# A change to a kernel

A Trainium2 kernel in raw Bass. Each change is traced through the code before it is run; then its result is given, and at the end why.

## The inputs

From the reference program:

~~~python
D_MODEL = 1024
BATCH = 1
SEQ = 256
DEPTH = 2
HEAD_DIM = 64
EPS = 1e-6
SWA_Q_HEADS = 8
SWA_KV_HEADS = 2
SWA_GROUP = SWA_Q_HEADS // SWA_KV_HEADS
WINDOW = 128
BLOCK = 128
SWA_WIDTH = SWA_Q_HEADS * HEAD_DIM
KV_WIDTH = SWA_KV_HEADS * HEAD_DIM
SSM_WIDTH = D_MODEL // 2
SSM_GROUP_CH = 16
SSM_GROUPS = SSM_WIDTH // SSM_GROUP_CH
SSM_STATE = 64
DT_MIN = 0.001
DT_MAX = 0.1
EVEN_IN = SWA_WIDTH + 2 * KV_WIDTH + SSM_WIDTH
EVEN_MIX = SWA_WIDTH + SSM_WIDTH
SB_HEADS = D_MODEL // HEAD_DIM
SB_WIDTH = SB_HEADS * HEAD_DIM
SB_BLOCK = 128
D_FF = -(-8 * D_MODEL // (3 * 256)) * 256
N_EVEN = (DEPTH + 1) // 2
N_ODD = DEPTH // 2
DEPTH_2 = 1
GLA_HEADS = 4
GLA_DK = 64
GLA_DV = 128
GLA_LOWRANK = 16
GLA_TAU = 16.0
GLA_CHUNK = 64
MOBA_HEADS = 8
MOBA_DH = 64
MOBA_BLOCK = 256
MOBA_TOPK = 3
MOBA_QCHUNK = 128
REL_BUCKETS = 32
REL_MAX_DIST = 128
MEM_LEN = 256
MEM_HEADS = 4
MEM_DH = 128
N_GROUPS = 4
EXPERTS_PER_GROUP = 8
N_EXPERTS = N_GROUPS * EXPERTS_PER_GROUP
def setup_inputs(seed=0):
    out = dict(first_inputs(seed))
    for name, value in second_inputs(seed + 1).items():
        if name != "x":
            out[name + "_2"] = value
    return out
def setup_inputs(seed=0):
    import zlib
    import numpy as np
    out = dict(_drawn_inputs(seed))
    spreads = {}
    factors = {'even_norm': 3.682,
     'q_norm': 5.761,
     'k_norm': 8.0,
     'sinks': 4.31,
     'ssm_a_re': 56.502,
     'ssm_c_im': 2.692,
     'ssm_b_glu': 8.0,
     'odd_norm': 2.729,
     'g_mem_2': 8.0,
     'g_mix_2': 3.109,
     'b_alpha_2': 3.601,
     'g_gla_head_2': 3.69,
     'g_cross_2': 8.0,
     'b_router_group_2': 28.896,
     'b_router_expert_2': 57.288,
     'g_final_2': 8.057,
     'g_moe_2': 8.0,
     'w_router_group_2': 2.77,
     'w_router_expert_2': 2.835}
    for name, (base, spread) in spreads.items():
        noise = np.random.default_rng([zlib.crc32(name.encode()), seed]).standard_normal(out[name].shape)
        drawn = base * np.exp(spread * noise) if base else spread * noise
        out[name] = __import__('jax').numpy.asarray(drawn.astype(out[name].dtype))
    for name, factor in factors.items():
        out[name] = (out[name] * factor).astype(out[name].dtype)
    return out
~~~

## The kernel

This version passes the check below. Parts that the changes do not touch are left out, as marked.

~~~python
from contextlib import ExitStack
import math
import numpy as np
import concourse.bass as bass
from concourse import mybir
F32 = mybir.dt.float32
F32R = mybir.dt.float32r
I32 = mybir.dt.int32
U32 = mybir.dt.uint32
ALU = mybir.AluOpType
ACT = mybir.ActivationFunctionType
AX = mybir.AxisListType
P = 128
T = 256
D = 1024
KT = D // P
# ... lines 17 to 19 left out
STATES, GROUP_CH = 64, 16
STATE_TILES = 16
CHUNK = 4
CHUNKS = T // CHUNK
# ... lines 24 to 31 left out
SLABS = 12
RING = 6
HI_SLABS = 4
PIECE = 2048
UNIT = 256
FFN_UNITS = D_FF // UNIT
# ... lines 38 to 51 left out
FIRST_PIECE = {}
# ... lines 53 to 61 left out
EXPERT_FREE = [None if slab == 7 else FIRST_PIECE["c_q"] + 2 if slab == 6 else FIRST_PIECE["mem_v"] + 2 if slab >= 8 else
               max(k for k in range(FIRST_PIECE["moe"]) if k % RING == slab) + 1 for slab in EXPERT_SLAB]
VA = ["v", "a"]
# ... lines 65 to 72 stand in the diff
                ("sb1_pt", VA * 4), ("sb1_o", VA)]
             + [("norm3", ["v"] * 4), ("norm4", ["v"] * 4),
                ("g_q", ["a"]), ("g_k", ["a"]), ("g_v", ["a"] * 2), ("g_r", ["a"] * 2), ("g_alr", ["v"]),
# ... lines 76 to 89 left out
ROW_NORM = {0: 0, 1: 8, 2: 16, 3: 24, 4: 32, 6: 40, 7: 48, 5: 56}
ROW_LOADS, MISC_LOADS = 17, 9
RESIDUAL_NO = {"even_out": 0, "ffn0": 1, "odd_out": 2, "ffn1": 3, "mix_out": 4, "c_out": 5, "moe": 6}
ROW_D, ROW_BGLU, ROW_BALPHA, ROW_QN, ROW_KN, ROW_ARE, ROW_AIM, ROWS = 64, 68, 72, 74, 75, 76, 92, 108
ROW_MOE, COLS = ROWS, ROWS + KT
# ... lines 95 to 106 left out
        self.engine, self.sem, self.count = engine, sem, 0
    def mark(self, instruction):
        self.count += 1
        instruction.then_inc(self.sem, 1)
        return self.count
    def done(self, instruction):
        self.engine.wait_ge(self.sem, self.mark(instruction))
def build(nc, a, out):
    with ExitStack() as ctx:
        def sb(name, shape, dt=F32):
            return ctx.enter_context(nc.sbuf_tensor(name, shape, dt))
# ... lines 118 to 121 left out
        def sem(name):
            return ctx.enter_context(nc.semaphore(name))
        ring_byte = next_byte()
        ring = sb("ring", [P, SLABS, PIECE])
        X = sb("X", [P, 2, D])
        XN = sb("XN", [P, 2, D])
        HT_byte = next_byte()
        HT = sb("HT", [P, KT, T])
        MT = sb("MT", [P, KT, T])
        ident = sb("ident", [P, P])
        cols = sb("cols", [P, COLS])
# ... lines 133 to 148 left out
        sm = sb("sm", [P, 160])
        ssm = sb("ssm", [P, 24, 16])
        ARENA = 16900
        arena_byte = next_byte()
        arena = sb("arena", [P, ARENA])
# ... lines 154 to 164 left out
        scr = at(8192, 16, T)
        uT = at(14848, 4, T)
        qkv = at(13312, 2, 768)
        W1T = at(0, 2, STATE_TILES, P)
        W2 = [arena[:, 4096 + 2560 * i:6656 + 2560 * i].rearrange("p (t d c) -> p t d c", d=CHUNK + 1, c=32) for i in range(2)]
        W3 = at(9216, STATE_TILES, P)
        Ec, Es = at(11264, STATE_TILES, CHUNKS), at(12288, STATE_TILES, CHUNKS)
        U4 = at(15872, STATE_TILES, CHUNKS)
        W1n = [ring[:, RING + i, :].rearrange("p (t j c) -> p t j c", j=CHUNK, c=32) for i in range(2)]
        braw = MT[:, 0:2, :]
        craw = MT[:, 2:4, :].rearrange("p a (b c) -> p a b c", c=STATES)
        Cc = [MT[:, 2 + i, :].rearrange("p (t c) -> p t c", c=GROUP_CH) for i in range(2)]
        zC = [MT[:, 4 + 2 * i:6 + 2 * i, :].rearrange("p a (b c) -> p (a b) c", c=P) for i in range(2)]
        decay = MT[:, 4:8, :].rearrange("p a (b c) -> p (a b) c", c=CHUNKS)
        parity = sm[:, 97:99]
        yT = XN[:, 0, :].rearrange("p (a b) -> p a b", a=4)
        G = [XN[:, i, :].rearrange("p (t c) -> p t c", c=CHUNKS) for i in range(2)]
        swa = ring[:, SLABS - 4:SLABS, :].rearrange("p a b -> p (a b)")
        S0, PT0 = (swa[:, 3072 * i:3072 * (i + 1)].rearrange("p (a b) -> p a b", a=8) for i in range(2))
        kdup = swa[:, 6144:6656].rearrange("p (a b c) -> p a b c", a=2, b=2)
        swa_qT = swa[:, 6656:7680].rearrange("p (a b) -> p a b", a=4)
        swa_kT = swa[:, 7680:8192].rearrange("p (a b) -> p a b", a=2)
# ... lines 187 to 192 stand in the diff
        oq, ok, ov = at(0, 8, T), at(2048, 8, T), at(4096, 2, D)
        S1, A1, R1 = at(6144, 8, 384), at(9216, 8, 384), at(12288, 8, 384)
        g_q, g_k, g_v, g_r = at(0, 2, T), at(512, 2, T), at(1024, 2, 512), at(2048, 2, 512)
# ... lines 196 to 227 left out
        ps = ctx.enter_context(nc.psum_tensor("ps", [P, 8, 512], F32))
        bias_dram = nc.dram_tensor("bias_rows", (8, P, 384), F32, kind="Internal").ap()
        loaded = [sem(f"slot{i}_loaded") for i in range(RING)]
# ... lines 231 to 233 left out
        x_loaded, mem_loaded = [sem("x_loaded_0"), sem("x_loaded_1")], sem("mem_loaded")
        rows_loaded, ssm_loaded, misc_loaded = sem("rows_loaded"), sem("ssm_loaded"), sem("misc_loaded")
# ... lines 236 to 240 left out
        ident_ready, consts_ready = sem("ident_ready"), sem("consts_ready")
        bank_full = sem("bank_full")
        emptied = {"v": sem("vector_emptied"), "a": sem("scalar_emptied")}
# ... lines 244 to 249 left out
        s_decay = sem("ssm_decay_ready")
        s_ops, s_pow, s_zc, s_cc = (sem("ssm_operands_zeroed"), sem("ssm_powers_ready"), sem("ssm_c_spread"),
                                    sem("ssm_c_turned"))
        s_w1 = {"v": sem("input_weights_re"), "g": sem("input_weights_im")}
        s_w2 = {"v": sem("output_weights_re"), "g": sem("output_weights_im")}
# ... lines 255 to 260 stand in the diff
        swa_qn = sem("swa_qk_normed")
        scored, expd, probs = sem("scores_ready"), sem("exp_ready"), sem("probs_ready")
# ... lines 263 to 282 left out
        v_order, a_order, g_order = sem("vector_order"), sem("scalar_order"), sem("gpsimd_order")
        def full_count(name, i):
            return TILE_NO[(name, i)] + 1
# ... lines 286 to 290 left out
        def open_tile(pe, name, i):
            n = TILE_NO[(name, i)]
            if n >= 4:
                pe.wait_ge(emptied[TILE_WHO[n - 4]], TILE_WHO[:n - 3].count(TILE_WHO[n - 4]))
            return bank(name, i)
        def full_tile(eng, name, i):
            eng.wait_ge(bank_full, full_count(name, i))
            return bank(name, i)
        def wait_emptied(eng, name, i):
            who, n = emptied_count(name, i)
            eng.wait_ge(emptied[who], n)
        def wait_all_emptied(eng, name):
            n = TILE_COUNT[name]
            for i in range(max(0, n - 2), n):
                wait_emptied(eng, name, i)
        def over_teams(eng, first, team, lower=None, peel=False):
# ... lines 307 to 326 left out
        def _(sp):
# ... lines 328 to 461 left out
            for tb in range(2):
                sp.wait_ge(fin, tb + 1)
                sp.dma_start(out[0, tb * P:(tb + 1) * P, :], XN[:, tb, :]).then_inc(out_stored, 16)
            sp.wait_ge(out_stored, 32)
        @block.gpsimd
        def _(pool):
            o = Order(pool, g_order)
            o.done(pool.memset(ident[:, :], 0.0))
            pool.affine_select(out=ident[:, :], in_=ident[:, :], compare_op=ALU.not_equal, fill=1.0, base=0,
                               pattern=[[-1, P]], channel_multiplier=1).then_inc(ident_ready, 1)
# ... lines 472 to 486 left out
            o.done(pool.affine_select(out=causal[:, :], in_=causal[:, :], compare_op=ALU.is_ge, fill=0, base=0,
                                      pattern=[[1, P]], channel_multiplier=-1))
            pool.memset(causal[0:GLA_CHUNK, GLA_CHUNK:P], 0)
            for c in (T - 1, 383):
# ... lines 491 to 505 stand in the diff
            pool.wait_ge(g_order, c)
            pool.nop().then_inc(s_ops, 1)
            pool.wait_ge(g_order, o.count)
            pool.nop().then_inc(s_ops, 1)
# ... lines 510 to 516 left out
            pool.wait_ge(g_order, o.count)
            for g in range(2):
                n, c = slice(64 * g, 64 * g + 64), slice(16 * g, 16 * g + 16)
# ... lines 520 to 525 stand in the diff
            pool.wait_ge(g_order, o.count)
            for g in range(2):
                n, c = slice(64 * g, 64 * g + 64), slice(16 * g, 16 * g + 16)
# ... lines 529 to 539 stand in the diff
            o.done(pool.memset(bias_row[:, 383:384], NEG))
            pool.dma_start(bias_dram, bias_row[:, :].unsqueeze(1).to_broadcast([8, P, 384])).then_inc(bias_stored, 16)
            hd = qkv[:, :, 0:640].rearrange("p b (h d) -> p b h d", d=64)
# ... lines 543 to 552 left out
            pool.nop().then_inc(swa_qn, 1)
            pool.dma_start(moe_gain, a["g_moe_2"][0].rearrange("(p k) -> p k", k=KT)).then_inc(moe_gain_loaded, 16)
            pool.wait_ge(bias_stored, 16)
            pool.wait_ge(bank_full, full_count("norm4", 3))
# ... lines 557 to 560 left out
            pool.wait_ge(bank_full, full_count("g_oT", 1))
# ... lines 562 to 567 left out
            pool.iota(slot_no, [[0, TEAM], [1, SLOTS]], base=0, channel_multiplier=0,
                      allow_small_or_imprecise_dtypes=True).then_inc(moe_consts, 1)
            pool.dma_start(gfin, a["g_final_2"].partition_broadcast(P)).then_inc(gfin_loaded, 16)
        @block.scalar
        def _(act):
# ... lines 573 to 579 left out
            def norm_sq(n, src):
                for tb in range(2):
# ... lines 582 to 587 left out
                    act.activation(XN[:, tb, :], src[:, tb, :], ACT.Square, scale=1.0 / 32,
                                   accum_out=ms[:, 2 * n + tb:2 * n + tb + 1]).then_inc(mean_sq, 1)
            def norm_columns(n, dst=HT):
                for i in (1, 3):
                    b = full_tile(act, f"norm{n}", i)
                    for kk in range(2):
                        kt = 2 * i + kk
                        ins = act.activation(dst[:, kt, :], b[:, kk * T:(kk + 1) * T], ACT.Copy,
                                             scale=cols[:, ROW_NORM[n] + kt:ROW_NORM[n] + kt + 1])
                    ins.then_inc(emptied["a"], 1)
            def empty(name, i, dst, rearr=None, scale=1.0, n=512):
                b = full_tile(act, name, i)[:, 0:n]
                if rearr:
                    b = b.rearrange("p (a b) -> p a b", a=rearr)
                act.activation(dst, b, ACT.Copy, scale=scale).then_inc(emptied["a"], 1)
            def softmax_exp(name, S, heads, spans, scale=1.0):
                act.wait_ge(scored, ATT[name] + 1)
                for k, (c0, c1) in enumerate(spans):
                    for h in range(heads):
                        i = k * heads + h
                        ins = act.activation(S[:, h, c0:c1], S[:, h, c0:c1], ACT.Exp, bias=sm[:, 16 + i:17 + i],
                                             scale=scale, accum_out=sm[:, 32 + i:33 + i])
# ... lines 610 to 613 left out
            def norm_columns_split(n, hi=HT_hi):
                for i in (1, 3):
                    b = full_tile(act, f"norm{n}", i)
                    for kk in range(2):
                        kt = 2 * i + kk
                        ins = act.activation(hi[:, kt, :], b[:, kk * T:(kk + 1) * T], ACT.Copy,
                                             scale=cols[:, ROW_NORM[n] + kt:ROW_NORM[n] + kt + 1])
                    ins.then_inc(ht_hi, 1)
            def piece_hi_part(name, n, it=None):
# ... lines 623 to 625 left out
                act.wait_ge(loaded[k % RING], turn if it is None else it * (16 * LOOP_PIECES // RING) + turn)
# ... lines 627 to 629 left out
                act.activation(piece_hi[:, h % HI_SLABS, :], ring[:, k % RING, :], ACT.Copy).then_inc(hi_made, 1)
            def glu(layer):
                base = layer * FFN_UNITS
                def unit(u, pieces, it=None):
                    act.wait_ge(gu_full, base + u + 1 if it is None else it * 4 + (base + u + 1))
                    act.activation(GE[:, u % 2, :], ps[:, 2 * (u % 2), :], ACT.Exp, scale=-1.0).then_inc(gate_exp, 1)
# ... lines 636 to 645 left out
            act.activation(dt_rows.rearrange("j (g n) -> j g n", g=2), log_dt.unsqueeze(2).to_broadcast([16, 2, STATES]),
                           ACT.Exp).then_inc(s_dt, 1)
            act.wait_ge(s_th, 1)
            act.activation(ssm[:, 9, :], ssm[:, 3, :], ACT.Exp, scale=float(CHUNK))
            act.activation(ssm[:, 4, :], ssm[:, 3, :], ACT.Exp).then_inc(s_decay, 1)
# ... lines 651 to 672 stand in the diff
                for j in range(CHUNK):
                    o.mark(act.activation(W3.rearrange("p (i r) c -> p r i c", r=4)[32 * j:32 * j + 32, r, :, 32 * j:P],
                                          b[32 * r:32 * r + 32, :, 0:P - 32 * j], ACT.Copy))
# ... lines 676 to 701 stand in the diff
            act.wait_ge(s_bneg, 1)
            for i in range(2):
                b = full_tile(act, "glu", i)
                for f in range(2):
                    ins = act.activation(scr[:, 8 + 2 * i + f, :], b[:, f * T:(f + 1) * T], ACT.Exp, scale=-1.0,
                                         bias=ssm[:, 20, 2 * i + f:2 * i + f + 1])
                ins.then_inc(emptied["a"], 1)
# ... lines 709 to 729 left out
            for half in range(2):
# ... lines 731 to 734 left out
                act.activation(A1, A1, ACT.Ln, bias=one[:, 0:1]).then_inc(expd, 1)
# ... lines 736 to 855 left out
        def _(pe):
# ... lines 857 to 892 left out
            def token_major(name, count, src=HT, first=0):
                for i in range(first, first + count):
                    w = piece(FIRST_PIECE[name] + i, 8)
                    b = open_tile(pe, name, i)
                    for tb in range(2):
                        for kt in range(KT):
                            ins = pe.matmul(b[:, tb * 256:(tb + 1) * 256], src[:, kt, tb * P:(tb + 1) * P], w[:, kt, :],
                                            start=(kt == 0), stop=(kt == KT - 1))
                            if i > first and tb == kt == 0:
                                ins.then_inc(piece_used, 1)
                    ins.then_inc(bank_full, 1)
                pe.wait_ge(bank_full, full_count(name, first + count - 1))
                pe.nop().then_inc(piece_used, 1)
# ... lines 906 to 965 left out
            def glu(layer, peel=3):
# ... lines 967 to 1003 left out
                pe.nop().then_inc(piece_used, 1)
            def scores(name, q, k, heads=range(8)):
                for h in heads:
                    b = open_tile(pe, name + "_s", h)
                    pe.matmul(b[:, 0:T], q(h)[:, P:T], k(h)[:, 0:T], start=True, stop=True)
                    pe.matmul(b[:, T:384], q(h)[:, 0:P], k(h)[:, 0:P], start=True, stop=True).then_inc(bank_full, 1)
            def turn_probs(name, S, ready, heads=range(8)):
                pe.wait_ge(ready[0], ready[1])
                for h in heads:
# ... lines 1013 to 1015 left out
                    ins.then_inc(bank_full, 1)
            def weighted_values(name, PT, v):
                for t in range(2):
# ... lines 1019 to 1026 left out
                    ins.then_inc(bank_full, 1)
                wait_all_emptied(pe, name + "_o")
            pe.wait_ge(ident_ready, 1)
            pe.wait_ge(rows_loaded, 16 * ROW_LOADS)
            pe.transpose(open_tile(pe, "cols", 0)[:, 0:ROWS], rows[:, :], ident[0:ROWS, 0:ROWS])
            pe.wait_ge(s_dt, 1)
            pe.transpose(bank("cols", 0)[:, P:P + 16], dt_rows, ident[0:16, 0:16]).then_inc(bank_full, 1)
            norm(0)
            feature_major("u", 2)
            pe.wait_ge(s_zc, 1)
            for i in range(2):
                b = open_tile(pe, "ssm_c", i)
# ... lines 1039 to 1062 stand in the diff
            for t in range(STATE_TILES):
                r, i = t % 4, t // 4
                for part in range(2):
                    ins = pe.matmul(b[32 * r:32 * r + 32, i * P:(i + 1) * P], W1n[part][:, t, CHUNK - 1, :],
# ... lines 1067 to 1072 stand in the diff
                for t in range(8 * half, 8 * half + 8):
                    o = ps[:, 4 + half, CHUNKS * (t % 8):CHUNKS * (t % 8 + 1)]
                    pe.matmul(o, W3[:, t, :], U4[:, t, :], start=True, stop=False, skip_group_check=True)
# ... lines 1076 to 1078 left out
                ins.then_inc(s_y, 1)
            pe.wait_ge(swa_qn, 1)
            for i in range(2):
                b = open_tile(pe, "swa_qT", i)
# ... lines 1083 to 1086 left out
                ins.then_inc(bank_full, 1)
            b = open_tile(pe, "swa_kT", 0)
            for kv in range(2):
                for tb in range(2):
                    ins = pe.transpose(b[:, kv * T + tb * P:kv * T + (tb + 1) * P], kdup[:, tb, kv, :], ident[:, :])
            ins.then_inc(bank_full, 1)
            wait_all_emptied(pe, "swa_qT")
# ... lines 1094 to 1100 stand in the diff
            output_part("even_out_a", range(2), 0, 4)
            for i in range(2):
                pe.wait_ge(s_mixin, i + 1)
# ... lines 1104 to 1376 left out
        def _(ve):
# ... lines 1378 to 1400 left out
            def empty(name, i, dst, rearr=None, scale=None, n=512):
                b = full_tile(ve, name, i)[:, 0:n]
                if rearr:
                    b = b.rearrange("p (a b) -> p a b", a=rearr)
                if scale is None:
                    ve.tensor_copy(dst, b).then_inc(emptied["v"], 1)
                else:
                    ve.tensor_scalar(dst, b, scale, None, ALU.mult).then_inc(emptied["v"], 1)
# ... lines 1409 to 1449 left out
            def norm_columns_split(n, hi=HT_hi, lo=HT_lo):
                for i in range(4):
# ... lines 1452 to 1464 left out
                    ins.then_inc(emptied["v"], 1)
            def piece_lo_part(name, n, it=None):
# ... lines 1467 to 1469 left out
                ve.tensor_tensor(piece_lo[k % RING][:, :], ring[:, k % RING, :],
                                 piece_hi[:, h % HI_SLABS, :].bitcast(F32), ALU.subtract).then_inc(split, 1)
            def glu(layer):
                base = layer * FFN_UNITS
                def unit(u, pieces, it=None):
# ... lines 1475 to 1490 left out
                    ve.tensor_tensor(HB_lo[:, buf, :], H, HB_hi[:, buf, :].bitcast(F32), ALU.subtract).then_inc(hidden, 1)
# ... lines 1492 to 1494 left out
                with ve.Fori(0, (FFN_UNITS - 3) // LOOP_UNITS) as it:
                    for u in range(1, 1 + LOOP_UNITS):
# ... lines 1497 to 1502 stand in the diff
            ve.tensor_copy(cols[:, 0:ROWS], b[:, 0:ROWS]).then_inc(emptied["v"], 1)
            ve.wait_ge(emptied["v"], 1)
            are, aim = cols[:, ROW_ARE:ROW_ARE + 16], cols[:, ROW_AIM:ROW_AIM + 16]
            K = lambda i: ssm[:, i, :]
            o.mark(ve.tensor_scalar(cols[:, ROW_QN:ROW_QN + 1], cols[:, ROW_QN:ROW_QN + 1], 0.125, None, ALU.mult))
            ve.tensor_scalar(ssm[:, 20, 0:4], cols[:, ROW_BGLU:ROW_BGLU + 4], -1.0, None, ALU.mult).then_inc(s_bneg, 1)
            o.mark(ve.tensor_tensor(K(3), are, K(1), ALU.mult))
            o.done(ve.tensor_tensor(K(2), aim, K(1), ALU.mult))
            magic = 1.5 * 2.0 ** 23
# ... lines 1512 to 1515 left out
            o.done(ve.tensor_scalar(K(9), K(9), magic, None, ALU.subtract))
            for c in (c1, c2, c3):
                o.done(ve.scalar_tensor_tensor(K(2), K(9), -c, K(2), ALU.mult, ALU.add))
            o.done(ve.tensor_scalar(K(5), K(2), 3.1415925, -3.1415925, ALU.min, ALU.max))
# ... lines 1520 to 1525 stand in the diff
            o.mark(ve.tensor_tensor(K(10), mag, cos, ALU.mult))
            o.done(ve.tensor_tensor(K(11), mag, sin, ALU.mult))
            lam = [[p[:, :, d] for p in pow_l] for d in range(CHUNK)]
            for p, k in zip(pow_l, (10, 11)):
                o.mark(ve.tensor_copy(p[:, :, 0], K(k)))
            ve.wait_ge(v_order, o.count)
            def product(out, x, y):
# ... lines 1533 to 1535 left out
                ve.wait_ge(v_order, o.count)
# ... lines 1537 to 1556 left out
            ve.wait_ge(v_order, o.count)
            small = lambda v: v[:, :, 0:CHUNK - 1]
            of_w = lambda k: K(k).unsqueeze(2).to_broadcast([P, STATE_TILES, CHUNK - 1])
            back = [p[:, :, CHUNK - 2::-1] for p in pow_w]
            for out_, sign, (x, y) in ((0, ALU.subtract, (14, 15)), (1, ALU.add, (15, 14))):
                o.mark(ve.tensor_tensor(small(pow_t[0]), small(pow_l[0]), of_w(x), ALU.mult))
# ... lines 1563 to 1574 stand in the diff
            ve.wait_ge(b_loaded, 32)
            ve.wait_ge(s_ops, 1)
            ve.wait_ge(bank_full, full_count("norm0", 3))
# ... lines 1578 to 1580 left out
            ve.wait_ge(v_order, o.count)
            for g in range(2):
                n, c = slice(64 * g, 64 * g + 64), slice(16 * g, 16 * g + 16)
# ... lines 1584 to 1589 stand in the diff
                    n, c = slice(64 * g, 64 * g + 64), slice(16 * g, 16 * g + 16)
                    ve.tensor_scalar(Cc[i][n], b[n, :, c], sign, None, ALU.mult)
                ve.tensor_scalar(W2[i][:, :, 0, :], b, sign, None, ALU.mult).then_inc(emptied["v"], 1)
            wait_emptied(ve, "ssm_c", 1)
            ve.nop().then_inc(s_cc, 1)
            for i in range(2):
                o.mark(ve.tensor_tensor(vtmp[i], per_j(Cc[i]), per_c(pow_l[i]), ALU.mult))
            ve.wait_ge(v_order, o.count)
            for g in range(2):
                n, c = slice(64 * g, 64 * g + 64), slice(16 * g, 16 * g + 16)
# ... lines 1600 to 1632 stand in the diff
                ec, es = hs(Ec), hs(Es)
                vre, vim = ps[:, 4 + half, :], ps[:, 6 + half, :]
                ve.wait_ge(s_v, half + 1)
                for d, x, y in ((p0, vre, ec), (p1, vim, es), (p2, vim, ec), (p3, vre, es)):
                    o.mark(ve.tensor_tensor(d, x, y, ALU.mult))
                ve.wait_ge(v_order, o.count)
                o.mark(ve.tensor_tensor(p0, p0, p1, ALU.add))
                o.done(ve.tensor_tensor(p2, p2, p3, ALU.subtract))
                for g_, d in zip(G, (p0, p2)):
                    o.mark(ve.tensor_tensor_scan(hs(g_), hs(decay), d, 0.0, ALU.mult, ALU.add))
                ve.wait_ge(v_order, o.count)
# ... lines 1644 to 1685 stand in the diff
            for i in range(2):
                e = scr[:, 8 + 2 * i:10 + 2 * i, :]
# ... lines 1688 to 1690 left out
                ve.tensor_tensor(MT[:, 4 + 2 * i:6 + 2 * i, :], e, y[:, 2 * i:2 * i + 2, :], ALU.mult).then_inc(s_mixin, 1)
# ... lines 1692 to 1710 left out
            flat = lambda v: v.rearrange("p a b -> p (a b)")
            for half in range(2):
                name = f"sb{half}"
                masked_scores(name, S1, lambda h: [(0, 384, mask_sb[:, :])])
                ve.nop().then_inc(scored, 1)
# ... lines 1716 to 2030 left out
~~~

## The check

Each version is built for the chip and then run in the instruction-level simulator with its race detector on. The run must end, and the outputs must be finite and agree with the reference within bounds. A version can fail by a data race, a semaphore race, a deadlock, NaN or inf, wrong values, a read of memory that it has not written, or a refusal by the build. The simulator fills memory that was never written with NaN and refuses most reads of bytes that still belong to an earlier tile.

## Change 1, to the kernel above

~~~diff
--- before.py
+++ after.py
@@ -65,8 +65,8 @@
 ATTENTION = [("_s", ["v"] * 8), ("_pt", VA * 4), ("_o", ["v", "a"])]
 def attention_tiles(name):
     return [(name + part, who) for part, who in ATTENTION]
-TILE_PLAN = ([("cols", ["v"]), ("norm0", VA * 2), ("u", ["a"] * 2), ("ssm_c", ["v"] * 2), ("kv", ["a"]),
-              ("ssm_w", ["a"] * 8), ("q", ["a"] * 2), ("ssm_k", ["a"]), ("swa_qT", VA), ("swa_kT", ["v"]),
+TILE_PLAN = ([("cols", ["v"]), ("norm0", VA * 2), ("u", ["a"] * 2), ("ssm_c", ["v"] * 2), ("ssm_w", ["a"] * 8),
+              ("kv", ["a"]), ("q", ["a"]), ("ssm_k", ["a"]), ("q", ["a"]), ("swa_qT", ["a"] * 2), ("swa_kT", ["v"]),
               ("swa_s", ["v"] * 8)]
              + [("glu", ["a"] * 2), ("swa_pt", VA * 4), ("swa_o", VA), ("norm1", ["v"] * 4), ("norm2", ["v"] * 4), ("odd_q0", VA), ("odd_k0", VA), ("sb0_s", ["v"] * 8), ("odd_v0", VA),
                 ("odd_q1", VA), ("odd_k1", VA), ("sb0_pt", VA * 4), ("sb0_o", VA), ("sb1_s", ["v"] * 8), ("odd_v1", VA),
@@ -187,6 +187,8 @@
         turned = [swa[:, 1024 * i:1024 * (i + 1)].rearrange("p (t c) -> p t c", c=CHUNKS) for i in range(4)]
         Xs = [swa[:, 4096 + 1024 * i:5120 + 1024 * i].rearrange("p (t c) -> p t c", c=CHUNKS) for i in range(2)]
         wtmp = [swa[:, 4096 + 1024 * i:5120 + 1024 * i].rearrange("p (t j c) -> p t j c", j=CHUNK, c=GROUP_CH) for i in range(2)]
+        chunk_no = swa[:, 8064:8128]
+        half_pi = sm[:, 99:100]
         pow_w = [swa[:, 7680 + 64 * i:7744 + 64 * i].rearrange("p (t j) -> p t j", j=CHUNK) for i in range(2)]
         pow_l = [swa[:, 7808 + 64 * i:7872 + 64 * i].rearrange("p (t j) -> p t j", j=CHUNK) for i in range(2)]
         pow_t = [swa[:, 7936 + 64 * i:8000 + 64 * i].rearrange("p (t j) -> p t j", j=CHUNK) for i in range(2)]
@@ -255,6 +257,8 @@
         s_w3, s_u4, s_dec = sem("chunk_weights_ready"), sem("chunked_inputs_ready"), sem("chunk_decay_ready")
         s_v, s_x, s_y = sem("chunk_inputs_full"), sem("chunk_states_ready"), sem("chunk_outputs_full")
         s_yc = sem("outputs_moved_by_scalar")
+        s_par, s_u4v = sem("group_parity_ready"), sem("chunked_inputs_by_vector")
+        s_ph, s_tab = sem("chunk_phases_ready"), sem("rotation_table_ready")
         swa_sq, swa_r = sem("swa_squares_ready"), sem("swa_roots_ready")
         s_gel, s_gele, s_yT = sem("gelu_arg_ready"), sem("gelu_exp_ready"), sem("gelu_ready")
         s_bneg, s_mixin = sem("glu_bias_ready"), sem("ssm_out_ready")
@@ -491,15 +495,19 @@
                 pool.memset(scan_heads[:, c:c + 1], 0.0)
             for c in range(0, T, GLA_CHUNK):
                 pool.memset(scan_chunks[:, c:c + 1], 0.0)
+            pool.iota(chunk_no, [[1, CHUNKS]], base=0, channel_multiplier=0, allow_small_or_imprecise_dtypes=True)
             pool.iota(iota8[:, :], [[1, 8]], base=0, channel_multiplier=0,
                       allow_small_or_imprecise_dtypes=True).then_inc(consts_ready, 1)
+            o.mark(pool.memset(ring[:, RING, :], 0.0))
+            o.mark(pool.memset(ring[:, RING + 1, :], 0.0))
+            for tb in range(2):
+                pool.wait_ge(x_loaded[tb], 16)
+            pool.wait_ge(rows_loaded, 16 * ROW_LOADS)
             for i, name in enumerate(("ssm_b_re", "ssm_b_im")):
                 pool.dma_start(braw[:, i, :].rearrange("p (j c) -> p j c", c=GROUP_CH),
                                a[name][0].rearrange("(j g) n c -> (g n) j c", g=2)).then_inc(b_loaded, 16)
             for i, name in enumerate(("ssm_c_re", "ssm_c_im")):
                 pool.dma_start(craw[:, i], a[name][0].rearrange("(i g) c n -> (g c) i n", g=8)).then_inc(ssm_loaded, 16)
-            o.mark(pool.memset(ring[:, RING, :], 0.0))
-            o.mark(pool.memset(ring[:, RING + 1, :], 0.0))
             for w in W2:
                 c = o.mark(pool.memset(w[:, :, 1:, :], 0.0))
             o.mark(pool.memset(W3, 0.0))
@@ -520,6 +528,11 @@
                 o.mark(pool.tensor_tensor(W1n[1][n, :, :, c], wtmp[0][n], wtmp[1][n], ALU.add))
             pool.wait_ge(g_order, o.count)
             pool.nop().then_inc(s_w1["g"], 1)
+            pool.wait_ge(s_decay, 1)
+            pool.wait_ge(bank_full, full_count("ssm_c", 1))
+            o.done(pool.tensor_copy(decay, ssm[:, 9, :].unsqueeze(2).to_broadcast([P, STATE_TILES, CHUNKS])))
+            o.done(pool.memset(decay[:, :, 0:1], 0.0))
+            pool.nop().then_inc(s_dec, 1)
             pool.wait_ge(s_cc, 1)
             for t, x, y in zip(wtmp, (1, 0), (0, 1)):
                 o.mark(pool.tensor_tensor(t, per_j(Cc[x]), per_c(pow_l[y]), ALU.mult))
@@ -529,11 +542,6 @@
                 o.mark(pool.tensor_tensor(W2[1][n, :, 1:, c], wtmp[0][n], wtmp[1][n], ALU.subtract))
             pool.wait_ge(g_order, o.count)
             pool.nop().then_inc(s_w2["g"], 1)
-            pool.wait_ge(s_decay, 1)
-            pool.wait_ge(bank_full, full_count("ssm_c", 1))
-            o.done(pool.tensor_copy(decay, ssm[:, 9, :].unsqueeze(2).to_broadcast([P, STATE_TILES, CHUNKS])))
-            o.done(pool.memset(decay[:, :, 0:1], 0.0))
-            pool.nop().then_inc(s_dec, 1)
             pool.wait_ge(misc_loaded, 16 * MISC_LOADS)
             for b, lo, hi in bucket_ranges():
                 pool.tensor_copy(bias_row[:, T - 1 - hi:T - lo], relT[:, b:b + 1].to_broadcast([8, hi - lo + 1]))
@@ -651,22 +659,49 @@
             act.activation(ssm[:, 7, :], ssm[:, 5, :], ACT.Sin)
             act.activation(ssm[:, 8, :], ssm[:, 6, :], ACT.Sin).then_inc(s_trig, 1)
             norm_columns(0)
-            for i in range(2):
-                empty("u", i, uT[:, 2 * i:2 * i + 2, :], 2)
-            wait_emptied(act, "u", 1)
             by_chunk = lambda v, r, j: v.rearrange("p i (c j) -> p j i c", j=CHUNK)[32 * r:32 * r + 32, j]
             by_tile = lambda v, r, j: v.rearrange("p (i r) c -> p r i c", r=4)[32 * j:32 * j + 32, r]
-            for r in range(4):
-                for j in range(CHUNK):
-                    o.mark(act.activation(by_tile(U4, r, j), by_chunk(uT, r, j), ACT.Copy))
+            def chunked_inputs(half, js):
+                for r in range(4):
+                    for j in js:
+                        o.mark(act.activation(by_tile(U4[:, 8 * half:8 * half + 8, :], r, j),
+                                              by_chunk(uT[:, 2 * half:2 * half + 2, :], r, j), ACT.Copy))
+            def input_weights(tiles):
+                for i in tiles:
+                    part, g = i // 2 % 2, 2 * (i // 4) + i % 2
+                    b = full_tile(act, "ssm_w", i).rearrange("p (a b) -> p a b", a=4)
+                    act.activation(W1T[:, part, 4 * g:4 * g + 4, :], b, ACT.Copy).then_inc(emptied["a"], 1)
+            act.wait_ge(s_ph, 1)
+            act.activation(Es, Es, ACT.Sin, scale=-2 * 3.1415925)
+            act.activation(Ec, Ec, ACT.Sin, scale=-2 * 3.1415925, bias=half_pi).then_inc(s_tab, 1)
+            empty("u", 0, uT[:, 0:2, :], 2)
+            act.wait_ge(ssm_loaded, 32)
+            act.wait_ge(s_par, 1)
+            for i in range(2):
+                for g in range(2):
+                    ins = act.activation(zC[i][:, :, 64 * g:64 * g + 64], craw[:, i], ACT.Copy, scale=parity[:, g:g + 1])
+            ins.then_inc(s_zc, 1)
+            wait_emptied(act, "u", 0)
+            chunked_inputs(0, range(CHUNK))
             act.wait_ge(a_order, o.count)
             act.nop().then_inc(s_u4, 1)
+            empty("u", 1, uT[:, 2:4, :], 2)
+            input_weights(range(4))
+            wait_emptied(act, "u", 1)
+            chunked_inputs(1, range(2))
+            act.wait_ge(a_order, o.count)
+            act.nop().then_inc(s_u4, 1)
+            input_weights(range(4, 8))
             empty("kv", 0, qkv[:, :, 512:768], 2)
-            for i in range(8):
-                b = full_tile(act, "ssm_w", i).rearrange("p (a b) -> p a b", a=4)
-                act.activation(W1T[:, i // 4, 4 * (i % 4):4 * (i % 4) + 4, :], b, ACT.Copy).then_inc(emptied["a"], 1)
-            for i in range(2):
-                empty("q", i, qkv[:, :, 256 * i:256 * i + 256], 2)
+            empty("q", 0, qkv[:, :, 0:256], 2)
+            wait_emptied(act, "q", 0)
+            squares = HT[:, :, :].rearrange("p a b -> p (a b)")
+            def head_squares(heads):
+                for tb in range(2):
+                    for h in heads:
+                        o.mark(act.activation(squares[:, 640 * tb + 64 * h:640 * tb + 64 * h + 64],
+                                              qkv[:, tb, 64 * h:64 * h + 64], ACT.Square, scale=0.125,
+                                              accum_out=sm[:, 100 + 10 * tb + h:101 + 10 * tb + h]))
             b = full_tile(act, "ssm_k", 0).rearrange("p (i c) -> p i c", i=4)
             act.wait_ge(s_ops, 2)
             for r in range(4):
@@ -676,26 +711,25 @@
             act.wait_ge(a_order, o.count)
             act.nop().then_inc(s_w3, 1)
             act.nop().then_inc(emptied["a"], 1)
+            empty("q", 1, qkv[:, :, 256:512], 2)
             wait_emptied(act, "q", 1)
-            act.wait_ge(bank_full, full_count("q", 1))
-            squares = HT[:, :, :].rearrange("p a b -> p (a b)")
-            for tb in range(2):
-                for h in range(10):
-                    o.mark(act.activation(squares[:, 640 * tb + 64 * h:640 * tb + 64 * h + 64], qkv[:, tb, 64 * h:64 * h + 64], ACT.Square, scale=0.125,
-                                          accum_out=sm[:, 100 + 10 * tb + h:101 + 10 * tb + h]))
+            head_squares(range(10))
             act.wait_ge(a_order, o.count)
             act.nop().then_inc(swa_sq, 1)
             for half in range(2):
                 act.wait_ge(s_y, half + 1)
                 b = ps[:, 4 + half, :].rearrange("p (t c) -> p t c", c=CHUNKS)
-                for j in range(2 * half, CHUNK):
+                for j in range(2):
                     for r in range(4):
                         o.mark(act.activation(by_chunk(yT[:, 2 * half:2 * half + 2, :], r, j), by_tile(b, r, j), ACT.Copy))
-            act.wait_ge(a_order, o.count)
-            act.nop().then_inc(s_yc, 1)
-            act.wait_ge(s_gel, 1)
-            act.activation(scr[:, 4:8, :], scr[:, 0:4, :], ACT.Exp, scale=-1.0).then_inc(s_gele, 1)
-            empty("swa_qT", 1, swa_qT[:, 2:4, :], 2, scale=cols[:, ROW_QN:ROW_QN + 1])
+                act.wait_ge(a_order, o.count)
+                act.nop().then_inc(s_yc, 1)
+            for i in range(2):
+                empty("swa_qT", i, swa_qT[:, 2 * i:2 * i + 2, :], 2, scale=cols[:, ROW_QN:ROW_QN + 1])
+            for half in range(2):
+                act.wait_ge(s_gel, half + 1)
+                act.activation(MT[:, 4 + 2 * half:6 + 2 * half, :], MT[:, 2 * half:2 * half + 2, :], ACT.Exp,
+                               scale=-1.0).then_inc(s_gele, 1)
             act.wait_ge(scored, 1)
             act.activation(sm[:, 48:64], sm[:, 64:80], ACT.Exp)
             softmax_exp("swa", S0, 8, ((0, T), (T, 384))).then_inc(expd, 1)
@@ -1039,24 +1073,29 @@
                 for jq in range(4):
                     ins = pe.transpose(b[:, jq * P:(jq + 1) * P], zC[i][:, jq, :], ident[:, :])
                 ins.then_inc(bank_full, 1)
-            token_major("kv", 1)
             for i in range(8):
-                pe.wait_ge(s_w1["v" if i < 4 else "g"], 1)
+                part, g = i // 2 % 2, 2 * (i // 4) + i % 2
+                pe.wait_ge(s_w1["g" if part else "v"], 1)
                 b = open_tile(pe, "ssm_w", i)
                 for r in range(4):
                     ins = pe.transpose(b[:, r * P:(r + 1) * P],
-                                       W1n[i // 4][:, 4 * (i % 4) + r, :, :].rearrange("p j c -> p (j c)"), ident[:, :])
+                                       W1n[part][:, 4 * g + r, :, :].rearrange("p j c -> p (j c)"), ident[:, :])
                 ins.then_inc(bank_full, 1)
-            token_major("q", 1)
-            pe.wait_ge(s_u4, 1)
-            wait_all_emptied(pe, "ssm_w")
-            for half in range(2):
+            def chunk_inputs(half):
                 for t in range(8 * half, 8 * half + 8):
                     c = slice(CHUNKS * (t % 8), CHUNKS * (t % 8 + 1))
                     for i in range(2):
                         ins = pe.matmul(ps[:, 4 + 2 * i + half, c], W1T[:, i, t, :], U4[:, t, :], start=True, stop=True)
                 ins.then_inc(s_v, 1)
-            token_major("q", 1, first=1)
+            pe.wait_ge(s_u4, 1)
+            wait_emptied(pe, "ssm_w", 3)
+            chunk_inputs(0)
+            token_major("kv", 1)
+            wait_all_emptied(pe, "ssm_w")
+            pe.wait_ge(s_u4, 2)
+            pe.wait_ge(s_u4v, 1)
+            chunk_inputs(1)
+            token_major("q", 1)
             pe.wait_ge(s_w2["v"], 1)
             pe.wait_ge(s_w2["g"], 1)
             b = open_tile(pe, "ssm_k", 0)
@@ -1067,6 +1106,7 @@
                                     W2[part][:, t, 0:CHUNK, :].rearrange("p d c -> p (d c)"), start=(part == 0),
                                     stop=(part == 1), skip_group_check=True)
             ins.then_inc(bank_full, 1)
+            token_major("q", 1, first=1)
             pe.wait_ge(s_w3, 1)
             for half in range(2):
                 pe.wait_ge(s_x, half + 1)
@@ -1094,7 +1134,7 @@
             wait_emptied(pe, "swa_kT", 0)
             scores("swa", lambda h: swa_qT[64 * (h % 2):64 * (h % 2) + 64, h // 2, :],
                    lambda h: swa_kT[64 * (h % 2):64 * (h % 2) + 64, h // 4, :])
-            pe.wait_ge(s_yT, 1)
+            pe.wait_ge(s_yT, 2)
             feature_major("glu", 1, uT, 4)
             turn_probs("swa", S0, (probs, 1))
             weighted_values("swa", PT0, lambda h, kb: qkv[:, kb, 640 + 64 * (h // 4):704 + 64 * (h // 4)])
@@ -1497,6 +1537,9 @@
                         unit(u, (3 * u + 4, 3 * u + 5, 3 * u + 6), it)
                 unit(FFN_UNITS - 2, (3 * FFN_UNITS - 2, 3 * FFN_UNITS - 1))
                 unit(FFN_UNITS - 1, ())
+            ve.wait_ge(ident_ready, 1)
+            ve.memset(half_pi, math.pi / 2)
+            ve.tensor_reduce(parity, ident.rearrange("p (a b c) -> p b a c", a=4, b=2), AX.XY, ALU.add).then_inc(s_par, 1)
             norm(0, X)
             b = full_tile(ve, "cols", 0)
             ve.tensor_copy(ssm[:, 1, :], b[:, P:P + 16])
@@ -1520,6 +1563,14 @@
             o.done(ve.scalar_tensor_tensor(K(6), K(5), -1.0, K(5), ALU.mult, ALU.max))
             ve.tensor_scalar(K(6), K(6), -1.0, math.pi / 2, ALU.mult, ALU.add).then_inc(s_th, 1)
             norm_columns(0)
+            ve.wait_ge(consts_ready, 1)
+            o.done(ve.tensor_scalar(K(22), K(2), CHUNK / (2 * math.pi), None, ALU.mult))
+            o.done(ve.tensor_tensor(Es, K(22).unsqueeze(2).to_broadcast([P, STATE_TILES, CHUNKS]),
+                                    chunk_no.unsqueeze(1).to_broadcast([P, STATE_TILES, CHUNKS]), ALU.mult))
+            whole = lambda v: v.rearrange("p t c -> p (t c)")
+            o.done(ve.tensor_scalar(whole(Ec), whole(Es), 1.0, magic, ALU.mult, ALU.add))
+            o.done(ve.scalar_tensor_tensor(whole(Es), whole(Ec), magic, whole(Es), ALU.subtract, ALU.subtract))
+            ve.scalar_tensor_tensor(whole(Ec), whole(Es), -1.0, whole(Es), ALU.mult, ALU.max).then_inc(s_ph, 1)
             ve.wait_ge(s_trig, 1)
             ve.wait_ge(s_decay, 1)
             mag, sin, cos = K(4), K(7), K(8)
@@ -1563,12 +1614,6 @@
                 o.done(ve.tensor_tensor(small(pow_t[1]), small(pow_l[1]), of_w(y), ALU.mult))
                 o.done(ve.tensor_tensor(back[out_], small(pow_t[0]), small(pow_t[1]), sign))
             ve.nop().then_inc(s_pow, 1)
-            o.done(ve.tensor_reduce(parity, ident.rearrange("p (a b c) -> p b a c", a=4, b=2), AX.XY, ALU.add))
-            ve.wait_ge(ssm_loaded, 32)
-            for i in range(2):
-                for g in range(2):
-                    ins = ve.tensor_scalar(zC[i][:, :, 64 * g:64 * g + 64], craw[:, i], parity[:, g:g + 1], None, ALU.mult)
-            ins.then_inc(s_zc, 1)
             per_c = lambda v: v.unsqueeze(3).to_broadcast([P, STATE_TILES, CHUNK, GROUP_CH])
             per_j = lambda v: v.unsqueeze(2).to_broadcast([P, STATE_TILES, CHUNK, GROUP_CH])
             vtmp = [XN[:, i, :].rearrange("p (t j c) -> p t j c", j=CHUNK, c=GROUP_CH) for i in range(2)]
@@ -1584,6 +1629,14 @@
                 o.mark(ve.tensor_tensor(W1n[0][n, :, :, c], vtmp[0][n], vtmp[1][n], ALU.subtract))
             ve.wait_ge(v_order, o.count)
             ve.nop().then_inc(s_w1["v"], 1)
+            by_chunk = lambda v, r, j: v.rearrange("p i (c j) -> p j i c", j=CHUNK)[32 * r:32 * r + 32, j]
+            by_tile = lambda v, r, j: v.rearrange("p (i r) c -> p r i c", r=4)[32 * j:32 * j + 32, r]
+            wait_emptied(ve, "u", 1)
+            for r in range(4):
+                for j in range(2, CHUNK):
+                    o.mark(ve.tensor_copy(by_tile(U4[:, 8:16, :], r, j), by_chunk(uT[:, 2:4, :], r, j)))
+            ve.wait_ge(v_order, o.count)
+            ve.nop().then_inc(s_u4v, 1)
             for i, sign in enumerate((1.0, -1.0)):
                 b = full_tile(ve, "ssm_c", i).rearrange("p (t c) -> p t c", c=32)
                 for g in range(2):
@@ -1600,33 +1653,8 @@
                 o.mark(ve.tensor_tensor(W2[0][n, :, 1:, c], vtmp[0][n], vtmp[1][n], ALU.add))
             ve.wait_ge(v_order, o.count)
             ve.nop().then_inc(s_w2["v"], 1)
-            def double_angle(x):
-                o.mark(ve.tensor_tensor(K(21), x[0], x[0], ALU.mult))
-                o.mark(ve.tensor_tensor(K(22), x[1], x[1], ALU.mult))
-                o.done(ve.tensor_tensor(K(23), x[0], x[1], ALU.mult))
-                o.mark(ve.tensor_tensor(K(18), K(21), K(22), ALU.subtract))
-                o.done(ve.tensor_scalar(K(19), K(23), 2.0, None, ALU.mult))
-            o.mark(ve.memset(Ec[:, :, 0:1], 1.0))
-            o.mark(ve.memset(Es[:, :, 0:1], 0.0))
-            double_angle((cos, sin))
-            double_angle((K(18), K(19)))
-            n = 1
-            while n < CHUNKS:
-                t0 = XN[:, 0, 0:16 * n].rearrange("p (j t) -> p j t", t=n)
-                t1 = XN[:, 1, 0:16 * n].rearrange("p (j t) -> p j t", t=n)
-                pc = K(18).unsqueeze(2).to_broadcast([P, 16, n])
-                psn = K(19).unsqueeze(2).to_broadcast([P, 16, n])
-                o.mark(ve.tensor_tensor(t0, Ec[:, :, 0:n], pc, ALU.mult))
-                o.done(ve.tensor_tensor(t1, Es[:, :, 0:n], psn, ALU.mult))
-                o.done(ve.tensor_tensor(Ec[:, :, n:2 * n], t0, t1, ALU.subtract))
-                o.mark(ve.tensor_tensor(t0, Ec[:, :, 0:n], psn, ALU.mult))
-                o.done(ve.tensor_tensor(t1, Es[:, :, 0:n], pc, ALU.mult))
-                o.done(ve.tensor_tensor(Es[:, :, n:2 * n], t0, t1, ALU.add))
-                n *= 2
-                if n < CHUNKS:
-                    double_angle((K(18), K(19)))
             ve.wait_ge(s_dec, 1)
-            ve.wait_ge(s_w2["g"], 1)
+            ve.wait_ge(s_tab, 1)
             for half in range(2):
                 hs = lambda v: v[:, 8 * half:8 * half + 8, :].rearrange("p t c -> p (t c)")
                 p0, p1, p2, p3 = (hs(v) for v in turned)
@@ -1644,42 +1672,44 @@
                 for d, x, y in ((p0, G[0], ec), (p1, G[1], es), (p2, G[0], es), (p3, G[1], ec)):
                     o.mark(ve.tensor_tensor(d, hs(x), y, ALU.mult))
                 ve.wait_ge(v_order, o.count)
+                ve.wait_ge(s_w2["g"], 1)
                 o.mark(ve.tensor_tensor(hs(Xs[0]), p0, p1, ALU.subtract))
                 o.done(ve.tensor_tensor(hs(Xs[1]), p2, p3, ALU.add))
                 ve.nop().then_inc(s_x, 1)
             ve.wait_ge(swa_sq, 1)
             rsqrt(sm[:, 100:120], sm[:, 140:160])
             ve.nop().then_inc(swa_r, 1)
-            by_chunk = lambda v, r, j: v.rearrange("p i (c j) -> p j i c", j=CHUNK)[32 * r:32 * r + 32, j]
-            by_tile = lambda v, r, j: v.rearrange("p (i r) c -> p r i c", r=4)[32 * j:32 * j + 32, r]
-            ve.wait_ge(s_y, 2)
-            b = ps[:, 5, :].rearrange("p (t c) -> p t c", c=CHUNKS)
-            for j in range(2):
-                for r in range(4):
-                    o.mark(ve.tensor_copy(by_chunk(yT[:, 2:4, :], r, j), by_tile(b, r, j)))
-            ve.wait_ge(v_order, o.count)
-            ve.wait_ge(s_yc, 1)
-            for i in range(4):
-                o.mark(ve.scalar_tensor_tensor(uT[:, i, :], uT[:, i, :], cols[:, ROW_D + i:ROW_D + i + 1],
-                                               yT[:, i, :], ALU.mult, ALU.add))
-            ve.wait_ge(v_order, o.count)
-            y, t, e = uT, scr[:, 0:4, :], scr[:, 4:8, :]
-            o.done(ve.tensor_tensor(t, y, y, ALU.mult))
-            o.done(ve.tensor_scalar(t, t, 0.044715, 1.0, ALU.mult, ALU.add))
-            o.done(ve.scalar_tensor_tensor(t.rearrange("p a b -> p (a b)"), t.rearrange("p a b -> p (a b)"),
-                                           2 * math.sqrt(2 / math.pi), y.rearrange("p a b -> p (a b)"),
-                                           ALU.mult, ALU.mult))
-            ve.tensor_scalar(t, t, -87.0, None, ALU.max).then_inc(s_gel, 1)
-            empty("swa_qT", 0, swa_qT[:, 0:2, :], 2, scale=cols[:, ROW_QN:ROW_QN + 1])
+            y, t, e = uT, MT[:, 0:4, :], MT[:, 4:8, :]
+            for half in range(2):
+                hs = lambda v: v[:, 2 * half:2 * half + 2, :]
+                flat = lambda v: v.rearrange("p a b -> p (a b)")
+                ve.wait_ge(s_y, half + 1)
+                b = ps[:, 4 + half, :].rearrange("p (t c) -> p t c", c=CHUNKS)
+                for j in range(2, CHUNK):
+                    for r in range(4):
+                        o.mark(ve.tensor_copy(by_chunk(hs(yT), r, j), by_tile(b, r, j)))
+                ve.wait_ge(v_order, o.count)
+                ve.wait_ge(s_yc, half + 1)
+                for i in range(2 * half, 2 * half + 2):
+                    o.mark(ve.scalar_tensor_tensor(uT[:, i, :], uT[:, i, :], cols[:, ROW_D + i:ROW_D + i + 1],
+                                                   yT[:, i, :], ALU.mult, ALU.add))
+                ve.wait_ge(v_order, o.count)
+                o.done(ve.tensor_tensor(hs(t), hs(y), hs(y), ALU.mult))
+                o.done(ve.tensor_scalar(hs(t), hs(t), 0.044715, 1.0, ALU.mult, ALU.add))
+                o.done(ve.scalar_tensor_tensor(flat(hs(t)), flat(hs(t)), 2 * math.sqrt(2 / math.pi), flat(hs(y)),
+                                               ALU.mult, ALU.mult))
+                ve.tensor_scalar(hs(t), hs(t), -87.0, None, ALU.max).then_inc(s_gel, 1)
             empty("swa_kT", 0, swa_kT, 2, scale=cols[:, ROW_KN:ROW_KN + 1])
             spans = ((0, T), (T, 384))
             masked_scores("swa", S0, lambda h: [(0, 384, mask_swa[:, :])])
             ve.wait_ge(misc_loaded, 16 * MISC_LOADS)
             maxima(S0, 8, spans, sink=sinks[:, :])
-            ve.wait_ge(s_gele, 1)
-            o.done(ve.tensor_scalar(e, e, 1.0, None, ALU.add))
-            o.done(ve.reciprocal(e, e))
-            ve.tensor_tensor(y, y, e, ALU.mult).then_inc(s_yT, 1)
+            for half in range(2):
+                hs = lambda v: v[:, 2 * half:2 * half + 2, :]
+                ve.wait_ge(s_gele, half + 1)
+                o.done(ve.tensor_scalar(hs(e), hs(e), 1.0, None, ALU.add))
+                o.done(ve.reciprocal(hs(e), hs(e)))
+                ve.tensor_tensor(hs(y), hs(y), hs(e), ALU.mult).then_inc(s_yT, 1)
             normalise(S0, 8, spans, 1, sink=True)
             pt_even("swa", PT0, 384)
             empty("swa_o", 0, MT[:, 0:2, :], 2)
~~~

### Trace

1. Hunks in order.
- TILE_PLAN: `ssm_w` before `kv`, `q` split around `ssm_k`, both `swa_qT` tiles to "a".
- Views: `chunk_no` (swa 8064:8128) and `half_pi` (sm 99).
- Semaphores: `s_par`, `s_u4v`, `s_ph`, `s_tab`.
- Pool: an iota, ring memsets moved up, waits on x and rows before the B/C loads, decay built before W2.
- Scalar: table sines, `zC`, split U4, reordered W1T, `q` and yT, exp in MT.
- PE: reordered `ssm_w`, `chunk_inputs` per half, `kv` and `q` moved, `s_yT` 2.
- Vector: early parity, phases, half of U4 half 1, no doubling loop, gelu per half.

2. Tile numbers. cols 0, norm0 1-4, u 5-6, ssm_c 7-8, ssm_w 9-16, kv 17, q0 18, ssm_k 19, q1 20, swa_qT 21-22, swa_kT 23. PE opens them in exactly that order. Scalar empties norm0 (2), u0, u1, ssm_w 0-3, 4-7, kv, q0, ssm_k, q1, swa_qT 0, 1: the plan's "a" order. Vector empties cols, norm0 (2), ssm_c 0, 1, then swa_kT: the "v" order. Counts match, provided `TILE_NO` numbers a repeated name onward, as (q,1). Its construction is left out. A builder that restarts the index would leave (q,1) without a number; this stays a residual risk.

3. Can the early part deadlock? Scalar waits `s_ph`, which Vector raises after its norm columns and `consts_ready`. Vector then waits `s_trig` and `s_decay`, both raised by Scalar before `s_ph`. Scalar empties u0, waits `s_par` (Vector's start) and `ssm_loaded` 32, and raises `s_zc`. Pool's loads now wait for x and rows; the loading lines are left out, but the rows are already needed by the first PE transpose. PE passes `s_zc` and makes ssm_c. Tile 11 (ssm_w 2) needs tile 7 emptied by Vector, which first waits for u1. Scalar empties u1 before `input_weights(range(4))`, so no cycle closes.

4. Rest of that chain. Tile 16 waits for tile 12, emptied in Scalar's first four. PE then waits `s_u4` 1, already raised, and ssm_w 3. `chunk_inputs(1)` waits for all of ssm_w, `s_u4` 2 and `s_u4v` 1; Vector raises the last before touching ssm_c. Pool raises `s_w1["g"]` before waiting for ssm_c, so PE's part-1 transposes are fed. `s_w2` of both engines precedes ssm_k and needs nothing later from PE. This holds.

5. Reordered weights. i=0: part 0, g 0; i=3: part 1, g 1; i=4: part 0, g 2; i=7: part 1, g 3. PE and Scalar use the same formula. Tiles 0-7 in both parts are therefore complete after ssm_w 3, what `chunk_inputs(0)` reads. Tiles 8-15 follow ssm_w 7.

6. U4. Half 0: `U4[:, 0:8]`, shape [32, 2, 64] against `uT[:, 0:2]`, all four j by Scalar. Half 1: Scalar j 0,1 writes partitions 0-63, Vector j 2,3 writes 64-127. Both wait for u1 emptied. The writes are disjoint and PE waits for both engines. Vector's copy has one input, so differing input quadrants cannot arise.

7. Is the phase table right? `K(22)` is 4θ/2π in turns. Es = x = K22·c, at c=0 zero, at c=63 at most about 126. Ec = x + magic; Es = round(x) - x = -f; Ec = |f|. Sin(-2π·Es) is sin 2πf, and Sin(π/2 - 2π|f|) is cos 2πf. Arguments stay within about ±3.1415925 and ±π/2. c=0 gives 0 and 1, as the deleted memsets did. Four-fold θ equals the two deleted doublings. An fp32 ulp at 126 is 7.6e-6 turns, so the phase error is order 5e-5 rad: small. Each dependent Vector op is behind `o.done`.

8. Who writes the table inputs? `chunk_no` is written by Pool iota before the iota8 that raises `consts_ready`; each core finishes its own earlier share first, so the increment covers it. Columns 8064:8128 begin where `pow_t[1]` (8000:8064) ends. `half_pi` is written by Vector ahead of its op carrying `s_ph`. sm 99 lies between parity 97:99 and the sums at 100. Ident is behind `ident_ready`.

9. Do Ec/Es at 11264:13312 overwrite something live early? W3 ends at 11264, qkv starts at 13312, W2 ends at 9216. Other arena views stand in lines left out. No printed overlap exists, and Vector reads the tables only after `s_tab`, raised on the later sine of an in-order engine.

10. `zC` (MT 4:8) and decay (same bytes). Pool writes decay after `full_count("ssm_c", 1)`, so PE has read zC. Cc overwrites craw only after ssm_c is full, hence after Scalar read craw for `s_zc`. Vector's scans wait `s_dec`.

11. The wait on `s_w2["g"]` moved later. `turned` is swa 0:4096, while Pool's `wtmp` is 4096:6144. The first Vector write there is Xs, now directly behind the wait. G lies in XN, whose vtmp readers are Vector's own and behind `v_order`. Closed.

12. PSUM. Half 0 of V uses banks 4, 6 and half 1 uses 5, 7. Vector reads 4 and 6 after `s_v` 1 while PE may write 5 and 7. y half 0 overwrites bank 4 after `s_x` 1; half 1 bank 5 after `s_x` 2. Scalar and Vector evacuate the same bank together: Scalar's `by_tile` reads quadrants j=0,1, Vector's quadrants 2,3. The Trainium skill's PSUM page says different quadrants of one bank may be accessed together. No collision.

13. yT is XN row 0. Half 0 writes columns 0:512 after `s_x` 1, when G half 0 has been read through `v_order`; G half 1 occupies 512:1024. Scalar writes j 0,1 columns, Vector 2,3; Vector waits `s_yc` half+1 before summing.

14. Gelu buffers. t = MT 0:4 covers braw and Cc, both read by Pool before `s_w2["g"]`, which Vector has passed. e = MT 4:8 covers decay; Scalar writes it after `s_gel`, later than both scans. `swa_o` overwrites MT 0:2 only after Vector waited `s_gele` 2. y is uT, both halves signalled by `s_yT` 2.

15. Late chain. Scalar's squares wait for q1 full through `empty`, so HT's last reader is done. That raises `swa_sq`, Vector's roots, Pool's `swa_qn`, PE's swa_qT. PE finishes both y halves before waiting `swa_qn`. Scalar empties swa_qT before `s_gel`, which Vector raises without needing swa_qT. PE's scores wait for swa_kT, emptied after gelu. `s_gele` and `s_yT` then follow. No cycle. The piece order u, kv, q is unchanged.

16. Weighing. No fault appears in the printed lines. The riskiest access is the shared evacuation of banks 4 and 5, closed by the quadrant split `range(2)` against `range(2, CHUNK)`. What remains is the numbering of the repeated `q` name and unseen early arena users. The forecast is a pass.

Verdict before the run: it passes the check (chance of passing: 80 in 100).

### Result

The version passed the check. It also gave the right result on a Trainium2 chip.

## Why change 1 passed

A near version failed with a data race:

~~~text
RaceCondition: Single-core race (core 0)
WRITE(arena) without proper synchronization with prior op READ(arena) which is PE instruction #232, but this WRITE is only synchronized with PE instructions through #226.
Prior Instruction I-2467 :  PE Matmult out=[dt.float32@ps_set+2625:[[4096, 128], [1, 63]]] in=[dt.float32@ring_set+22080:[[24576, 128], [1, 63]], dt.float32@arena_set+8128:[[16900, 128], [1, 128]]] start_tensor_calc=False stop_tensor_calc=True tile_size=(128, 128) tile_position=(0, 0) 
[cut]
~~~

From that version to this one:

~~~diff
--- before.py
+++ after.py
@@ -729,5 +729,5 @@
             for half in range(2):
                 act.wait_ge(s_gel, half + 1)
-                act.activation(scr[:, 4 + 2 * half:6 + 2 * half, :], scr[:, 2 * half:2 * half + 2, :], ACT.Exp,
+                act.activation(MT[:, 4 + 2 * half:6 + 2 * half, :], MT[:, 2 * half:2 * half + 2, :], ACT.Exp,
                                scale=-1.0).then_inc(s_gele, 1)
             act.wait_ge(scored, 1)
@@ -1680,5 +1680,5 @@
             rsqrt(sm[:, 100:120], sm[:, 140:160])
             ve.nop().then_inc(swa_r, 1)
-            y, t, e = uT, scr[:, 0:4, :], scr[:, 4:8, :]
+            y, t, e = uT, MT[:, 0:4, :], MT[:, 4:8, :]
             for half in range(2):
                 hs = lambda v: v[:, 2 * half:2 * half + 2, :]
~~~

The easiest break is the gelu scratch. Half 0 of the gelu starts once `s_y` reaches 1, while PE may still run half 1 of the outputs. `y, t, e = uT, MT[:, 0:4, :], MT[:, 4:8, :]` keeps that scratch out of PE's way. Its earlier users are finished: Pool's reads lie before `s_w2["g"]`, which Vector has waited for, and Vector's own scans read `decay` earlier.

The near version used `scr[:, 0:4, :]`, arena 8192:9216. `W2[1]` occupies 6656:9216, 160 columns a tile. The message's read at 8128 is 6656 + 9·160 + 32: tile 9, columns 8128:8256. Its output, `ps` 2625, is bank 5, tile 9; its other operand, ring 22080, is tile 9 of `Xs[1]`. So the read belongs to half 1. The writer is cut from the message; likely it is Vector's first product into half 0 of `t`, 8192:8704, ordered only through PE #226, not #232.

By address, `scr[:, 4:8, :]`, 9216:10240, also covered tiles 0 to 7 of `W3`. That overlap is harmless: PE reads those tiles only in half 0, which `s_y` 1 covers before `s_gel` 1 is raised, and its half 1 reads tiles 8 to 15, 10240:11264.

The rule, from the message and the code: a write needs a wait covering every other engine's last read of those bytes.

The trace in hindsight. The forecast was right. Step 14 decided it: it names earlier users of MT 0:4 and 4:8 and the waits that cover them. It never says that PE's half 1 still reads `W2` and `W3` when half 0 of the gelu begins, and step 16 ranks the shared evacuation of banks 4 and 5 as riskiest instead.

Step 9 is false in "No printed overlap exists": `scr` is 8192:12288 and `Ec` is 11264:12288, so they share 1024 columns. The printed gelu and glu code uses no `scr` row from 12 up, so no harm follows.

Step 2 rested on the left-out `TILE_NO` construction and step 9 on unseen arena users; the pass settles both in the simulator, and the correct chip result agrees.

To carry over. When a stage is split into halves that start on the first count of a semaphore, recheck every scratch range in columns against what the producer engine still reads for the second half, weights as well as data.
